# A change to a kernel

A Trainium2 kernel in raw Bass. Each change is traced through the code before it is run; then its result is given, and at the end why.

## The inputs

From the reference program:

~~~python
D_MODEL = 1024
BATCH = 1
SEQ = 128
DEPTH = 2
DEC_BATCH = 1
DEC_SEQ = 256
PAST_LEN = 128
GRID_W = 64
MIX_W = D_MODEL
NA_HEADS = 8
NA_HD = MIX_W // 2 // NA_HEADS
NA_W = NA_HEADS * NA_HD
NA_KH = 8
NA_KW = 16
NA_QCB = 16
NA_KCB = 32
CTX_QBLK = 128
GDN_HEADS = 4
GDN_DK = MIX_W // 2 // GDN_HEADS
GDN_DV = GDN_DK
GDN_W = GDN_HEADS * GDN_DV
CONV_K = 5
GDN_CHUNK = 64
ROPE_BASE = 10000.0
N_GROUPS = 4
EXP_PER_GROUP = 4
N_EXPERTS = N_GROUPS * EXP_PER_GROUP
TOP_K = 2
EXPERT_FF = D_MODEL // 2
EPS = 1e-6
N_IN = 3 * NA_W + 4 * GDN_W + 4 * GDN_HEADS
SPLITS = (NA_W, 2 * NA_W, 3 * NA_W, 3 * NA_W + 3 * GDN_W, 3 * NA_W + 4 * GDN_W, 3 * NA_W + 4 * GDN_W + 2 * GDN_HEADS)
kernel_name = "hybrid_na_gdn_hmoe_diffusion_step"
F32 = jnp.float32
~~~

The reference program's inputs, by name, type and shape:

~~~text
x_prompt: float32 [1, 128, 1024]
x_sample: float32 [1, 256, 1024]
c: float32 [1, 1024]
cache_k: float32 [1, 2, 128, 8, 64]
cache_v: float32 [1, 2, 128, 8, 64]
state_ssm: float32 [1, 2, 2, 4, 128, 128]
c_ctx: float32 [1024]
ada_w: float32 [2, 1024, 6144]
ada_b: float32 [2, 6144]
norm1_g: float32 [2, 1024]
norm2_g: float32 [2, 1024]
w_in: float32 [2, 1024, 3600]
w_out: float32 [2, 1024, 1024]
na_qn_g: float32 [2, 64]
na_kn_g: float32 [2, 64]
na_rpb: float32 [2, 8, 15, 31]
gdn_conv_w: float32 [2, 5, 1536]
gdn_a_log: float32 [2, 2, 4]
gdn_dt_bias: float32 [2, 2, 4]
gdn_norm_g: float32 [2, 128]
moe_w_rg: float32 [2, 1024, 4]
moe_b_rg: float32 [2, 4]
moe_w_re: float32 [2, 1024, 16]
moe_b_re: float32 [2, 16]
moe_w1: float32 [2, 16, 1024, 512]
moe_w3: float32 [2, 16, 1024, 512]
moe_w2: float32 [2, 16, 512, 1024]
~~~

## The kernel

This version passes the check below. Parts that the changes do not touch are left out, as marked.

~~~python
from contextlib import ExitStack
import concourse.bass as bass
import numpy as np
from concourse import mybir
ALU = mybir.AluOpType
ACT = mybir.ActivationFunctionType
F32 = mybir.dt.float32
BF16 = mybir.dt.bfloat16
I32 = mybir.dt.int32
U32 = mybir.dt.uint32
AX = mybir.AxisListType.X
P = 128
D = 1024
KC = D // P
CTX, LAT, PAST = 128, 256, 128
TOK = CTX + LAT
TILES = TOK // P
STREAM = [0, 1, 1]
DEPTH = 2
HEADS, HD = 8, 64
GRID_W, ROWS, NA_KW = 64, LAT // 64, 16
RPB_H, RPB_W = 15, 31
GH, GD = 4, 128
CONV = 5
N_IN = 3600
BA = 4 * GH
EXPERTS, GROUPS, PER = 16, 4, 4
# ... lines 28 to 30 left out
N_ADA, N_WIN, N_OUT = 12, 7, 2
EARLY = 4
# ... lines 33 to 36 left out
MOE_SLOTS = [0, 1, 2, 5, 3, 4]
STRIP, UNITS, QUAD = 32, 3, 4
CAPACITY = STRIP * UNITS
BATCHES = EXPERTS * UNITS // QUAD
UNITS_NA = TILES * HEADS
POINTS = UNITS_NA + 2
RULE_AT = 4
# ... lines 44 to 52 stand in the diff
        "ident": np.eye(P),
        "one": np.ones((P, 1)),
# ... lines 55 to 59 left out
    half = GD // 2
# ... lines 61 to 79 left out
    at, where, cols = 0, {}, []
# ... lines 81 to 86 left out
def pre_slabs():
    out = []
    for l in range(DEPTH):
        ada = [("ada", l, i) for i in range(EARLY, N_ADA)]
# ... lines 91 to 97 left out
    last = POINTS - 3
# ... lines 99 to 109 left out
    last = {r: max(s for s in range(UNITS) if r in quad_experts(s)) for r in range(QUAD)}
# ... lines 111 to 141 left out
    def __call__(self, sem, more=1):
# ... lines 143 to 146 left out
def heads(ap, n):
    return ap.unsqueeze(1).broadcast_to([ap.shape[0], n, ap.shape[1]])
def chunk(step, d):
    return (0, 1 + d, 2 - d)[step]
def flat(a):
    return a.rearrange("p h n -> p (h n)")
def program(nc, x_prompt, x_sample, c, cache_k, cache_v, state_ssm, c_ctx, ada_w, ada_b, norm1_g,
# ... lines 154 to 158 left out
    with ctx:
        def sb(name, shape, dt=F32):
            return ctx.enter_context(nc.sbuf_tensor(name, shape, dt))
        def sem(name):
            return ctx.enter_context(nc.semaphore(name))
        bank = [ctx.enter_context(nc.psum_tensor(f"bank{i}", [P, 512], F32)) for i in range(8)]
        tok_dram = nc.dram_tensor("tok_dram", [TOK, D], F32, kind="Internal").ap()
        raw_dram = nc.dram_tensor("raw_dram", [2, BLOCKS * MATS, BLOCK * BLOCK], F32, kind="Internal").ap()
        inv_dram = nc.dram_tensor("inv_dram", [2, 2, BLOCKS * MATS, BLOCK * BLOCK], F32, kind="Internal").ap()
        expert_dram = nc.dram_tensor("expert_dram", [(1 + OVER) * EXPERTS * CAP, D], F32, kind="Internal").ap()
        const = sb("const", list(tables.shape))
        ring = sb("ring", [P, PRE_SLOTS, SLAB])
# ... lines 171 to 177 left out
        w_ba = sb("w_ba", [P, DEPTH, KC, BA])
        w_rt = sb("w_rt", [P, DEPTH, KC, GROUPS + EXPERTS])
        b_rt = sb("b_rt", [P, DEPTH, GROUPS + EXPERTS])
        head_g = sb("head_g", [P, DEPTH, 2, HD])
        gdn_g = sb("gdn_g", [P, DEPTH, GD])
        gate_c = sb("gate_c", [P, DEPTH, 2, 8])
# ... lines 184 to 190 left out
        def tab(name):
            at, shape = where[name]
            size = int(np.prod(shape))
            flat = const[:, at:at + size]
            if len(shape) == 1:
                return flat
            names = "abcd"[:len(shape)]
            return flat.rearrange(f"p ({' '.join(names)}) -> p {' '.join(names)}",
                                  **{k: int(v) for k, v in zip(names, shape)})
        at_now = [0]
        def take(n, reset=None):
            if reset is not None:
                at_now[0] = reset
            at_now[0] += n
            assert at_now[0] <= ARENA, at_now[0]
            return arena[:, at_now[0] - n:at_now[0]]
# ... lines 207 to 214 left out
        v_sb = take(3 * 512).rearrange("p (t n) -> p t n", t=TILES)
        v_past = take(512)
        qT = take(4 * TOK).rearrange("p (h n) -> p h n", h=4)
        kT = take(4 * 512).rearrange("p (h n) -> p h n", h=4)
# ... lines 219 to 225 stand in the diff
        junk_c = take(768, 15360).rearrange("p (b t n) -> p b t n", b=2, t=TILES)
        CW = 2 + CTX + 2 + 2 + LAT + 2
        CO = CW - 4
        conv_in = take(2 * CW, 16384).rearrange("p (b n) -> p b n", b=2)
# ... lines 230 to 236 stand in the diff
        inv = work[:, 0:3072].rearrange("p (d m n) -> p d m n", d=2, m=MATS)
        inv_t = [work[:, a:a + 768].rearrange("p (m n) -> p m n", m=MATS) for a in (3072, 7168)]
# ... lines 239 to 246 left out
        k_end, state, v_new = by_head(sub_v), by_head(sub_x), by_head(sub_t)
# ... lines 248 to 288 left out
        choice = sm(96).rearrange("p (t c n) -> p t c n", t=TILES, c=2)
# ... lines 290 to 295 stand in the diff
        ada_full, ada_taken = sem("ada_full"), sem("ada_taken")
        slab_in = [sem(f"slab_in{i}") for i in range(PRE_SLOTS)]
        moe_in = [sem(f"moe_in{i}") for i in range(6)]
        c_exp, silu_c_ready = sem("c_exp"), sem("silu_c_ready")
        ss_ready, scale_ready = sem("ss_ready"), sem("scale_ready")
        x_half, x_ready = sem("x_half"), sem("x_ready")
        zn_ready = sem("zn_ready")
        past_in, kv_stored = sem("past_in"), sem("kv_stored")
        bias_in, bias_ready = [sem(f"bias_in{i}") for i in range(2)], sem("bias_ready")
        s_ready = sem("s_ready")
        pv_done, o_na_ready = sem("pv_done"), sem("o_na_ready")
        pads_ready, conv_ready, silu_ready = sem("pads_ready"), sem("conv_ready"), sem("silu_ready")
        gates_x, gates_e, gates_ready = sem("gates_x"), sem("gates_e"), sem("gates_ready")
        sq_ready, qr_ready, gq_normed = sem("sq_ready"), sem("qr_ready"), sem("gq_normed")
        zg_scaled = sem("zg_scaled")
        decay_rhs, decay_kept, gsum_ready, gexp_ready = map(sem, ("decay_rhs", "decay_kept", "gsum_ready", "gexp_ready"))
        raw_ready, raw_out, raw_in = sem("raw_ready"), sem("raw_out"), sem("raw_in")
        solved, solved_out, solved_in, zeroed = map(sem, ("solved", "solved_out", "solved_in", "zeroed"))
        pool_scaled = sem("pool_scaled")
        state_in, state_out = sem("state_in"), sem("state_out")
        osq_ready = sem("osq_ready")
        og_ready = sem("og_ready")
        tok_stored = sem("tok_stored")
        logits_full, router_x, router_e = sem("logits_full"), sem("router_x"), sem("router_e")
        routed, counted = sem("routed"), sem("counted")
        y_in = [sem(f"y_in{t}") for t in range(TILES)]
        combine_a, combine_b, combine_c = map(sem, ("combine_a", "combine_b", "combine_c"))
        out_stored = sem("out_stored")
        def expert_sems(tag):
# ... lines 325 to 330 left out
            s = {k: sem(f"{tag}_{k}") for k in names}
            s["gathered"] = [sem(f"{tag}_gathered{b}") for b in range(2)]
            s["y_stored"] = [sem(f"{tag}_y_stored{b}") for b in range(2)]
            return s
        es = expert_sems("moe")
        spare = [expert_sems(f"over{l}") for l in range(DEPTH)]
        spare_in = [[sem(f"over{l}_in{i}") for i in range(6)] for l in range(DEPTH)]
# ... lines 338 to 357 left out
        def arrived(eng, *name):
            eng.wait_ge(slab_in[pre_slot[name]], 16 * pre_turn[name])
        PHASES, LOADS, PLACE, TURN, HELD = expert_plan()
        slab_job = {}
        job = {}
        block = ctx.enter_context(nc.Block())
        @block.tensor
        def _(pe):
# ... lines 366 to 381 left out
            def mm(out, lhsT, rhs, start=True, stop=True):
                return nc.tensor.matmul(out, lhsT, rhs, start=start, stop=stop)
# ... lines 384 to 419 left out
            for l in range(DEPTH):
# ... lines 421 to 427 left out
                def gate_rows(which):
                    for s in range(2):
                        for half in range(2):
                            c0 = (2, 5)[which - 1] * KC + 4 * half
# ... lines 432 to 435 left out
                def transposed_norm(which, t0=0, t1=TILES):
                    for t in range(t0, t1):
                        pe.wait_ge(scale_ready, n(scale_ready))
                        for half in range(2):
# ... lines 440 to 443 left out
                            for q in range(4):
                                c0 = (4 * half + q) * P
                                last = mm(b[:, q * P:(q + 1) * P], x[:, t, c0:c0 + P], (diag1, diag2)[which - 1][:, t, :])
                            last.then_inc(for_act if half else for_dve, 1)
                def tile_in(which, t):
                    pe.wait_ge(dve_emptied, job["norm", l, which, t, 0])
                    pe.wait_ge(act_emptied, job["norm", l, which, t, 1])
                transposed_norm(1)
                def token_major(i, t):
# ... lines 453 to 457 left out
                    slab_job["win", l, i] = ("act", jobs["act"])
                def qk_cols(i, t):
                    pe.wait_ge(zn_ready, 6 * l + 3 * i + t + 1)
                    b = act_bank("qkT", l, i, t)
                    tr4(b, (z, z_k)[i][:, t, :]).then_inc(for_act, 1)
                arrived(pe, "win", l, 6)
# ... lines 464 to 470 stand in the diff
                        last = mm(b[:, t * BA:(t + 1) * BA], hT[:, k, t * P:(t + 1) * P], w_ba[:, l, k, :],
                                  k == 0, k == KC - 1)
                last.then_inc(for_dve, 1)
                def conv_cols(f):
                    pe.wait_ge(silu_ready, n(silu_ready))
                    b = act_bank("conv_back", l, f)
                    off = (0, CTX + 4, CTX + 4 + P)
                    for t in range(TILES):
                        last = tr(b[:, t * P:(t + 1) * P], conv_acc[:, f % 2, off[t]:off[t] + P])
                    last.then_inc(for_act, 1)
# ... lines 481 to 488 left out
                def decay_sums(j):
                    pe.wait_ge(decay_rhs, n(decay_rhs))
                    b = act_bank("dt", l, j)
                    mm(b[:], tab(("gt", "lt")[j % 2]), flat(decay_m[:, j % 2])).then_inc(for_act, 1)
                for f in range(12):
# ... lines 494 to 500 left out
                    for k in range(KC):
                        last = mm(b[:, 0:TOK], w[:, k, (f % 4) * P:(f % 4 + 1) * P], hT[:, k, :], k == 0, k == KC - 1)
# ... lines 503 to 505 left out
                        decay_sums(f - 5)
# ... lines 507 to 513 stand in the diff
                        b = act_bank("gT", l, t, s)
                        for h in range(GH):
                            last = tr(b[:, h * P:(h + 1) * P], gq[:, t, s, h, :])
                        last.then_inc(for_act, 1)
                def head_products(t):
                    pe.wait_ge(act_emptied, job["gT", l, t, 0])
                    for pair in range(2):
                        b = dve_bank("kkq", l, t, pair)
                        for i in range(2):
                            h = 2 * pair + i
                            last = mm(b[:, 256 * i:256 * i + 256], gT[:, t, h, 0, :], flat(gT[:, t, h]))
# ... lines 525 to 530 stand in the diff
                head_cols(1)
                token_major(0, 2)
                head_products(1)
                head_cols(2)
                arrived(pe, "win", l, 1)
# ... lines 536 to 551 left out
                tr4(b, k_past).then_inc(for_act, 1)
                units = [(t, h) for t in range(TILES) for h in range(HEADS)]
                def score(u):
                    t, h = units[u]
                    half = slice(64 * (h % 2), 64 * (h % 2) + 64)
                    keys = slice(0, P) if t == 0 else slice(P, 512)
                    b = act_bank("score", l, u)
# ... lines 559 to 566 stand in the diff
                    pe.wait_ge(act_emptied, job["score", l, u])
                    b = act_bank("probs", l, u)
# ... lines 569 to 571 left out
                def weigh(u):
                    t, h = units[u]
                    pe.wait_ge(act_emptied, job["probs", l, u])
# ... lines 575 to 581 left out
                def mixed_cols(ready, count, src, *name):
                    pe.wait_ge(ready, count)
                    tr4(act_bank(*name), src).then_inc(for_act, 1)
                def blocks(i):
                    return slice(BLOCK * i, BLOCK * (i + 1))
                low, high = slice(0, 64), slice(64, P)
                def pairs_first():
                    pe.wait_ge(solved_in, 16 * 14 * (l + 1))
                    b = dve_bank("y5", l)
                    for m in range(MATS):
                        c = blocks(m)
                        for g in (0, 2):
                            i, j = blocks(g), blocks(g + 1)
                            mm(b[j, c], inv[i, 0, m, j], inv_t[0][i, m, 0:BLOCK])
                            last = mm(b[i, c], inv[j, 1, m, i], inv_t[1][j, m, BLOCK:64])
# ... lines 597 to 728 left out
                pe.wait_ge(dve_emptied, job["mod_col", "ada", l, 11])
                gate_rows(1)
                gate_rows(2)
                for j in range(N_OUT):
                    arrived(pe, "wout", l, j)
                    w = wide(pre_slot["wout", l, j])
                    for t in range(TILES):
                        if j == 0:
                            pe.wait_ge(act_emptied, job["og", l, t])
                        b = dve_bank("wout", l, j, t)
                        for k in range(KC):
                            last = mm(b[:], hT[:, k, t * P:(t + 1) * P], w[:, k, :], k == 0, k == KC - 1)
                        last.then_inc(for_dve, 1)
                    slab_job["wout", l, j] = ("dve", jobs["dve"])
                transposed_norm(2, 0, 2)
# ... lines 744 to 749 stand in the diff
                    last.then_inc(logits_full, 1)
# ... lines 751 to 783 left out
                def up(b, j, s_, w):
                    for k in range(KC):
                        for u, (r, _) in enumerate(strips(s_)):
                            at = slice(STRIP * u, STRIP * (u + 1))
                            last = mm(b[at, :], xT_e[:, j, k, at], wide(w[r])[:, k, :], k == 0, k == KC - 1)
                    return last
                def down(half, j, s_, w):
                    for k in range(4):
                        for u, (r, _) in enumerate(strips(s_)):
                            at = slice(STRIP * u, STRIP * (u + 1))
# ... lines 794 to 837 left out
                def run_spare(s, slab_sems, again):
                    with pe.Fori(0, EXPERTS // QUAD) as q:
                        for s_ in range(UNITS):
                            n = q * UNITS + (again * BATCHES + s_)
                            r0 = quad_experts(s_)[0]
# ... lines 843 to 857 left out
                pe.wait_ge(act_emptied, jobs["act"])
# ... lines 859 to 867 left out
        def _(sp):
# ... lines 869 to 872 left out
            sp.dma_start(rows[0:120, 1, :], gdn_conv_w.rearrange("l t (f p) -> (l t f) p", p=P)).then_inc(rows_in, 16)
# ... lines 874 to 879 stand in the diff
                dst = slot(MOE_SLOTS[position]).rearrange("p (o k n) -> p o k n", o=1, k=src.shape[2])
                sp.dma_start(dst, src).then_inc(done, 16)
            def slab_done(name):
                who, no = slab_job[name]
                sp.wait_ge({"dve": for_dve, "act": for_act, "ada": ada_full}[who], no)
            def store_y(s, n, j, row):
                sp.wait_ge(s["y"], n * 2 + 2)
# ... lines 887 to 902 stand in the diff
                    sp.wait_ge(solved, l + 1)
                    for d in range(2):
# ... lines 905 to 922 stand in the diff
                    s = pre_slot[name]
                    if held_before(PRE[l], i):
                        slab_done(held_before(PRE[l], i))
                    elif l:
# ... lines 927 to 941 stand in the diff
                    s = MOE_SLOTS[PLACE[slab]]
# ... lines 943 to 976 left out
            for t in range(TILES):
                sp.wait_ge(x_ready, TILES * (2 * DEPTH - 1) + t + 1)
                dst = y_prompt[0] if t == 0 else y_sample[0, (t - 1) * P:t * P]
                sp.dma_start(dst, x[:, t, :]).then_inc(out_stored, 16)
            sp.wait_ge(out_stored, 16 * TILES)
            sp.wait_ge(kv_stored, 32 * DEPTH)
            sp.wait_ge(state_out, 32 * DEPTH)
            for b in range(2):
                sp.wait_ge(es["y_stored"][b], 16 * DEPTH * BATCHES // 2)
        @block.scalar
        def _(act):
# ... lines 988 to 996 left out
            act.wait_ge(consts_in, 16)
# ... lines 998 to 1014 stand in the diff
                n(ss_ready)
                f((junk1, junk2)[which - 1], x[:, t, half * 512:(half + 1) * 512], ACT.Square,
                  accum_out=ss[:, t, half:half + 1]).then_inc(ss_ready, 1)
            def modulated(l, which, t):
# ... lines 1019 to 1024 left out
                last.then_inc(act_emptied, 1)
            def gate_rows(l, which):
                for s in range(2):
                    dst = gate1[s] if which == 1 else gate2[:, s, :]
                    for half in range(2):
                        b = filled("gate", l, which, s, half)
                        f(dst[:, half * 512:(half + 1) * 512], b[:]).then_inc(act_emptied, 1)
            for l in range(DEPTH):
                for t in range(TILES):
                    if l:
                        act.wait_ge(x_ready, 6 * l - 2 + t)
                    elif t == 0:
                        act.wait_ge(x_in, 32)
# ... lines 1038 to 1041 left out
                def token_tile(which, t):
                    b = filled("win", l, which, t)
                    j = 3 * which + t
                    if which == 2:
                        f(v_sb[:, t, :], b[:]).then_inc(act_emptied, 1)
# ... lines 1047 to 1050 left out
                    f(sq[:, j % 2, :], b[:], ACT.Square).then_inc(act_emptied, 1)
                def qk_cols(which, t):
# ... lines 1053 to 1067 stand in the diff
                act.wait_ge(pads_ready, l + 1)
                def conv_silu(c):
                    act.wait_ge(conv_ready, 12 * l + c + 1)
                    f(conv_acc[:, c % 2, :], conv_acc[:, c % 2, :], ACT.Silu).then_inc(silu_ready, 1)
                def conv_back(c):
                    b = filled("conv_back", l, c)
                    if c < 8:
                        if c >= 2:
                            act.wait_ge(act_emptied, job["conv_back", l, c - 2])
                        for t in range(TILES):
                            last = f(junk_c[:, c % 2, t], b[:, t * P:(t + 1) * P], ACT.Square, accum_out=qss[:, t, c:c + 1])
                        if c == 7:
                            last.then_inc(sq_ready, 1)
                    f(gq[:, :, c // 4, c % 4, :], b[:, 0:TOK].rearrange("p (t n) -> p t n", t=TILES)).then_inc(act_emptied, 1)
                def decay_exp(j):
                    b = filled("dt", l, j)
                    f(flat(decays[:, j % 2, j // 2]), b[:], ACT.Exp).then_inc(act_emptied, 1)
                for c in range(12):
# ... lines 1086 to 1089 left out
                    f(conv_in[:, c % 2, CTX + 6:CTX + 6 + LAT], b[:, CTX:TOK]).then_inc(act_emptied, 1)
# ... lines 1091 to 1096 left out
                    if c == 1:
                        act.wait_ge(gates_x, l + 1)
                        link(f(gabs, gabs, ACT.Exp, scale=-1.0))
                        f(gabs, gabs, ACT.Ln, bias=one)
                        f(beta, ba[:, :, 0:8], ACT.Exp, scale=-1.0)
                        f(ea, gate_c[:, l, 0, :], ACT.Exp).then_inc(gates_e, 1)
                    if c == 5:
                        act.wait_ge(gsum_ready, l + 1)
# ... lines 1105 to 1117 stand in the diff
                token_tile(0, 2)
                head_cols(2)
# ... lines 1120 to 1126 left out
                qk_cols(1, 0)
                token_tile(2, 1)
# ... lines 1129 to 1137 stand in the diff
                    t, h = divmod(u, HEADS)
                    keys = CTX if t == 0 else LAT + PAST
                    b = filled("score", l, u)
                    act.wait_ge(s_ready, 24 * l + u + 1)
                    f(p_sb[:, u % 2, 0:keys], b[:, 0:keys], ACT.Exp, bias=neg_max[:, t, h:h + 1],
                      accum_out=row_sum[:, t, h:h + 1]).then_inc(act_emptied, 1)
                def probs_T(u):
# ... lines 1145 to 1148 left out
                    f(pT[:, u % 2, 0:keys], b[:, 0:keys]).then_inc(act_emptied, 1)
                def mixed_T(name, t, k0):
                    b = filled(name, l, t)
                    f(hT[:, k0:k0 + 4, t * P:(t + 1) * P], b[:].rearrange("p (k n) -> p k n", k=4)).then_inc(act_emptied, 1)
                def rule(k):
                    if k == 5:
# ... lines 1155 to 1158 left out
                        f(flat(o_acc[0]), b[:]).then_inc(act_emptied, 1)
                    elif k == 6:
                        for d in range(2):
# ... lines 1162 to 1165 left out
                            last.then_inc(act_emptied, 1)
# ... lines 1167 to 1179 left out
                for u in range(UNITS_NA):
                    if u + 1 < UNITS_NA:
# ... lines 1182 to 1189 stand in the diff
                gate_rows(l, 1)
# ... lines 1191 to 1201 left out
                for t in range(TILES):
                    for half in range(2):
                        b = filled("tok", l, t, half)
                        f(tok_sb[:, t, half * 512:(half + 1) * 512], b[:]).then_inc(act_emptied, 1)
# ... lines 1206 to 1245 left out
        def _(dve):
# ... lines 1247 to 1257 left out
            def tt(out, a, b, op=ALU.mult):
                return vec.tensor_tensor(out, a, b, op)
# ... lines 1260 to 1302 left out
            def ada_col(slab):
                _, layer, i = slab
                b = filled("mod_col", *slab)
                tt(mods[:, layer, 4 * i:4 * i + 4, :], b[:, 0:8].rearrange("p (q s) -> p q s", s=2),
                   over(cols[:, 0, 48 * layer + 4 * i:48 * layer + 4 * i + 4], 2), ALU.add).then_inc(dve_emptied, 1)
# ... lines 1308 to 1318 left out
            for l in range(DEPTH):
                mod = mods[:, l]
                plan = mixing_plan([name for name in PRE[l][EARLY if l == 0 else 0:] if name[0] == "ada"])
                def point(p):
                    _, rows_, cols_ = plan[p]
# ... lines 1324 to 1327 left out
                def modulated(which):
                    shift, scale = ((0, 1), (3, 4))[which - 1]
                    for t in range(TILES):
                        s = STREAM[t]
                        b = filled("norm", l, which, t, 0)
                        for k in range(4):
                            last = ts(hT[:, k, t * P:(t + 1) * P], b[:, k * P:(k + 1) * P],
                                      mod[:, scale * KC + k, s:s + 1], mod[:, shift * KC + k, s:s + 1],
                                      ALU.mult, ALU.add)
                        last.then_inc(dve_emptied, 1)
# ... lines 1338 to 1344 stand in the diff
                link(tt(ga, ba[:, :, 8:16], heads(gate_c[:, l, 1, :], TILES), ALU.add))
# ... lines 1346 to 1364 left out
                for c in range(12):
                    acc, src = conv_acc[:, c % 2, :], conv_in[:, c % 2, :]
                    dve.wait_ge(act_emptied, job["conv", l, c])
                    if c >= 2:
                        dve.wait_ge(for_act, job["conv_back", l, c - 2])
# ... lines 1370 to 1383 left out
                def qk_norm(j):
                    which, t = divmod(j, 3)
                    dst = (z, z_k)[which][:, t, :]
                    dst3 = dst.rearrange("p (h n) -> p h n", h=HEADS)
                    dve.wait_ge(act_emptied, job["win", l, which, t])
                    link(vec.reduce_sum(hss[:, j % 2, :], sq[:, j % 2, :].rearrange("p (h n) -> p h n", h=HEADS), AX))
                    inverse_root(hr[:, j % 2, :], hss[:, j % 2, :], 1.0 / HD)
                    link(tt(dst3, dst3, over(hr[:, j % 2, :], HD)))
                    stt(dst3, dst3, (HD ** -0.5, 1.0)[which], heads(head_g[:, l, which, :], HEADS),
                        ALU.mult, ALU.mult).then_inc(zn_ready, 1)
                def head_products(t):
# ... lines 1395 to 1408 left out
                    ts(n_exp[:, :, GH * t:GH * t + GH], gexp[:, :, 0, GH * t:GH * t + GH], -1.0).then_inc(raw_ready, 1)
                def substitution():
# ... lines 1411 to 1414 left out
                    link(vec.memset(sub_v[0:n_rows, 0:BLOCK * BLOCK:BLOCK + 1], 1.0))
                    for j in range(BLOCK - 2, 0, -1):
                        m = BLOCK - 1 - j
                        below = v3[:, 0:j, j + 1:BLOCK]
                        part = sub_x[0:n_rows, 0:j * m].rearrange("p (j m) -> p j m", j=j)
# ... lines 1420 to 1427 stand in the diff
                head_products(1)
                qk_norm(2)
                vec.memset(sub_v[32:64], 0.0)
# ... lines 1431 to 1437 stand in the diff
                    keys = CTX if t == 0 else LAT + PAST
                    dve.wait_ge(for_act, job["score", l, u])
# ... lines 1440 to 1662 left out
                for t in range(TILES + 1):
# ... lines 1664 to 1667 left out
                    if t:
                        dve.wait_ge(combine_c, 3 * l + t)
                        tt(x[:, t - 1, :], x[:, t - 1, :], y_first[:, t - 1, :], ALU.add).then_inc(x_ready, 1)
        @block.gpsimd
        def _(pool):
# ... lines 1673 to 1677 left out
            def tt(out, a, b, op=ALU.mult):
                return gp.tensor_tensor(out, a, b, op)
            pool.wait_ge(consts_in, 16)
            for l in range(DEPTH):
                if l:
                    pool.wait_ge(x_ready, 6 * l)
                pool.dma_start(k_past, cache_k[0, l].rearrange("s h d -> s (h d)")).then_inc(past_in, 16)
# ... lines 1685 to 1687 left out
                def decay_rows(j):
# ... lines 1689 to 1691 left out
                    tt(decay_m[:, d], heads(incl[d], GH), over(decay[:, t, 4 * d:4 * d + 4], P)).then_inc(decay_rhs, 1)
                def decay_masks(j):
                    t, d = divmod(j, 2)
                    pool.wait_ge(act_emptied, job["dt", l, j])
                    tt(decays[:, d, t], decays[:, d, t], heads(incl[d], GH)).then_inc(decay_kept, 1)
# ... lines 1697 to 1699 left out
                for j in range(6):
# ... lines 1701 to 1711 stand in the diff
                    if t:
# ... lines 1713 to 1715 left out
                        cos_, sin_ = (tab(k)[:, t - 1].unsqueeze(1).broadcast_to([P, 8, 2, 32]) for k in ("cos", "sin"))
# ... lines 1717 to 1721 left out
                        ins = tt(x2, turn[:, 2], turn[:, 0], ALU.add)
                    ins.then_inc(gq_normed, 1)
                pool.wait_ge(qr_ready, l + 1)
                pool.wait_ge(act_emptied, job["conv_back", l, 7])
                for t in range(TILES):
# ... lines 1727 to 1732 stand in the diff
                    tt(zg_t, zg_t, heads(gdn_g[:, l, :], GH)).then_inc(zg_scaled, 1)
                pool.wait_ge(zn_ready, 6 * l + 4)
# ... lines 1735 to 1743 stand in the diff
                        if step:
                            pool.wait_ge(for_dve, job["kv", l, step - 1, d])
# ... lines 1746 to 1758 stand in the diff
                pool.wait_ge(tok_stored, 48 * (l + 1))
                first, end = l * BATCHES, (l + 1) * BATCHES
                for n_ in range(first, end):
# ... lines 1762 to 1767 left out
                    pool.indirect_dma_start(
                        out=x_e[:, n_ % 2, :], out_offset=None, in_=tok_dram,
                        in_offset=bass.IndirectOffsetOnAxis(ap=idx[:, c_:c_ + 1], axis=0)).then_inc(es["gathered"][n_ % 2], 16)
# ... lines 1771 to 1819 left out
    for i, shape in enumerate(_OUTS):
# ... lines 1821 to 1824 left out
~~~

## The check

Each version is built for the chip and then run in the instruction-level simulator with its race detector on. The run must end, and the outputs must be finite and agree with the reference within bounds. A version can fail by a data race, a semaphore race, a deadlock, NaN or inf, wrong values, a read of memory that it has not written, or a refusal by the build. The simulator fills memory that was never written with NaN and refuses most reads of bytes that still belong to an earlier tile.

## Change 1, to the kernel above

~~~diff
--- before.py
+++ after.py
@@ -44,9 +44,10 @@
 BLOCK = 32
 BLOCKS = P // BLOCK
 MATS = TILES * GH
-N_SMALL = 3 * DEPTH + 7
+N_FIRST, N_SMALL = DEPTH + 2, 2 * DEPTH + 5
+BIAS_ROWS = ROWS + 2
 N_SCRAP = 1040
-ARENA = 19968
+ARENA = 20992
 def constants():
     t = np.arange(P)
     parts = {
@@ -219,7 +220,6 @@
         turn = take(1536, 11264).rearrange("p (b h a n) -> p b h a n", b=3, h=8, a=2)
         diag1 = take(TILES * P, 11264).rearrange("p (t n) -> p t n", t=TILES)
         junk1 = take(512)
-        bias = take(2 * 1024, 13312).rearrange("p (b h n) -> p b h n", b=2, h=4)
         z_k = take(3 * 512, 13312).rearrange("p (t n) -> p t n", t=TILES)
         sq = take(1024, 15360).rearrange("p (b n) -> p b n", b=2)
         p_sb = take(768, 15360).rearrange("p (b n) -> p b n", b=2)
@@ -230,7 +230,8 @@
         conv_acc = take(2 * CO).rearrange("p (b n) -> p b n", b=2)
         decay_m = take(1024, 18432).rearrange("p (b h n) -> p b h n", b=2, h=GH)
         weighed = take(2 * MATS * P, 16384).rearrange("p (d m n) -> p d m n", d=2, m=MATS)
-        k_past = take(512)
+        k_past = take(512, 14848)
+        bias = [take(4 * BIAS_ROWS * GRID_W, at).rearrange("p (h r n) -> p h r n", h=4, r=BIAS_ROWS) for at in (19456, 13312)]
         junk_g = k_past.rearrange("p (h n) -> p h n", h=GH)
         gate1 = [take(1024, 9728), take(1024, 12288)]
         work = ring[:, 0:3, :].rearrange("p s n -> p (s n)")
@@ -290,6 +291,7 @@
         chosen, place, shifted = smt(16), smt(16), smt(16)
         pair_f, t1 = sm(8), sm(1)
         consts_in, rows_in, weights_in, x_in = map(sem, ("consts_in", "rows_in", "weights_in", "x_in"))
+        gates_in = sem("gates_in")
         dve_step, act_step, pool_step = map(sem, ("dve_step", "act_step", "pool_step"))
         for_dve, dve_emptied = sem("for_dve"), sem("dve_emptied")
         for_act, act_emptied = sem("for_act"), sem("act_emptied")
@@ -464,7 +466,7 @@
                 for t in range(TILES):
                     tile_in(1, t)
                     token_major(6, t)
-                pe.wait_ge(weights_in, 16 * N_SMALL)
+                pe.wait_ge(gates_in, 16 * N_FIRST)
                 b = dve_bank("ba", l)
                 for t in range(TILES):
                     for k in range(KC):
@@ -507,7 +509,6 @@
                     if f >= 2:
                         conv_cols(f - 2)
                 conv_cols(10)
-                conv_cols(11)
                 def head_cols(t):
                     pe.wait_ge(gq_normed, 3 * l + t + 1)
                     for s in (1, 0):
@@ -525,6 +526,7 @@
                         last.then_inc(for_dve, 1)
                 arrived(pe, "win", l, 0)
                 token_major(0, 0)
+                conv_cols(11)
                 head_cols(0)
                 token_major(0, 1)
                 head_products(0)
@@ -559,8 +561,9 @@
                     last = mm(b[:, 0:keys.stop - keys.start], qT[half, h // 2, t * P:(t + 1) * P],
                               kT[half, h // 2, keys], True, t == 0)
                     if t:
-                        pe.wait_ge(bias_ready, 4 * l + 2 * (t - 1) + h // 4 + 1)
-                        last = mm(b[:, 0:LAT], tab("flip"), bias[:, h // 4, h % 4, :], False, True)
+                        pe.wait_ge(bias_ready, 2 * l + h // 4 + 1)
+                        r0 = BIAS_ROWS - ROWS if t == 1 else 0
+                        last = mm(b[:, 0:LAT], tab("flip"), flat(bias[h // 4][:, h % 4, r0:r0 + ROWS, :]), False, True)
                     last.then_inc(for_act, 1)
                 def probs_cols(u):
                     t, h = units[u]
@@ -744,6 +747,7 @@
                 pe.wait_ge(ada_taken, jobs["ada"])
                 def logits(t):
                     tile_in(2, t)
+                    pe.wait_ge(weights_in, 16 * N_SMALL)
                     for k in range(KC):
                         last = mm(bank[3][:, t * 20:(t + 1) * 20], hT[:, k, t * P:(t + 1) * P], w_rt[:, l, k, :],
                                   k == 0, k == KC - 1)
@@ -874,6 +878,24 @@
             sp.dma_start(rows[0:8, 2, :], c_ctx.rearrange("(k p) -> k p", p=P)).then_inc(rows_in, 16)
             sp.dma_start(rows[8:16, 2, :], c.rearrange("b (k p) -> (b k) p", p=P)).then_inc(rows_in, 16)
             sp.dma_start(const[:], tables).then_inc(consts_in, 16)
+            sp.dma_start(x[:, 0, :], x_prompt[0]).then_inc(x_in, 16)
+            sp.dma_start(x[:, 1:3, :], x_sample.rearrange("b (t p) n -> p (b t) n", p=P)).then_inc(x_in, 16)
+            def spread(out, vector, done):
+                sp.dma_start(out, vector.unsqueeze(0).broadcast_to([P] + list(vector.shape))).then_inc(done, 16)
+            def gate_weights():
+                spread(gate_c[:, :, 0, :], gdn_a_log.rearrange("l d h -> l (d h)"), gates_in)
+                spread(gate_c[:, :, 1, :], gdn_dt_bias.rearrange("l d h -> l (d h)"), gates_in)
+                for l in range(DEPTH):
+                    sp.dma_start(w_ba[:, l], w_in[l].rearrange("(k p) n -> p k n", p=P)[:, :, N_IN - BA:N_IN]).then_inc(gates_in, 16)
+            def small_weights():
+                spread(head_g[:, :, 0, :], na_qn_g, weights_in)
+                spread(head_g[:, :, 1, :], na_kn_g, weights_in)
+                spread(gdn_g[:], gdn_norm_g, weights_in)
+                spread(b_rt[:, :, 0:4], moe_b_rg, weights_in)
+                spread(b_rt[:, :, 4:20], moe_b_re, weights_in)
+                for l in range(DEPTH):
+                    sp.dma_start(w_rt[:, l, :, 0:4], moe_w_rg[l].rearrange("(k p) n -> p k n", p=P)).then_inc(weights_in, 16)
+                    sp.dma_start(w_rt[:, l, :, 4:20], moe_w_re[l].rearrange("(k p) n -> p k n", p=P)).then_inc(weights_in, 16)
             EXPERT_W = [w.rearrange("l e (k p) n -> p (l e) k n", p=P) for w in (moe_w1, moe_w3, moe_w2)]
             def put(position, m, e, done):
                 src = EXPERT_W[m][:, bass.ds(e, 1)]
@@ -887,16 +909,23 @@
                 dst = expert_dram.rearrange("(b r) n -> r b n", r=P)[:, bass.ds(row, 1)]
                 sp.dma_start(dst, y_e[:, j, :].unsqueeze(1)).then_inc(s["y_stored"][j], 16)
             for l in range(DEPTH):
+                def bias_rows(half):
+                    for row in range(2):
+                        for h in range(4):
+                            at = ((l * HEADS + 4 * half + h) * RPB_H + 5 - row) * RPB_W + NA_KW - GRID_W
+                            src = bass.AP(na_rpb.tensor, at, [[1, GRID_W], [RPB_W, BIAS_ROWS], [1, GRID_W]])
+                            sp.dma_start(bias[half][row * GRID_W:(row + 1) * GRID_W, h], src).then_inc(bias_in[half], 16)
                 def blocks_out():
-                    for t in range(TILES):
-                        sp.wait_ge(raw_ready, 3 * l + t + 1)
+                    for ts_ in ((0, 1), (2,)):
+                        sp.wait_ge(raw_ready, 3 * l + ts_[-1] + 1)
                         for d in range(2):
                             for b in range(BLOCKS):
                                 at = slice(BLOCK * b, BLOCK * (b + 1))
-                                r = MATS * b + GH * t
-                                sp.dma_start(raw_dram[d, r:r + GH].rearrange("m (j i) -> j m i", j=BLOCK),
-                                             inv[at, d, GH * t:GH * t + GH, at]).then_inc(raw_out, 16)
-                    sp.wait_ge(raw_out, 16 * 24 * (l + 1))
+                                m = slice(GH * ts_[0], GH * ts_[-1] + GH)
+                                r = slice(MATS * b + m.start, MATS * b + m.stop)
+                                sp.dma_start(raw_dram[d, r].rearrange("m (j i) -> j m i", j=BLOCK),
+                                             inv[at, d, m, at]).then_inc(raw_out, 16)
+                    sp.wait_ge(raw_out, 16 * 16 * (l + 1))
                     sp.dma_start(sub_v[0:48], raw_dram[0]).then_inc(raw_in, 16)
                     sp.dma_start(sub_x[64:112], raw_dram[1]).then_inc(raw_in, 16)
                 def blocks_back():
@@ -905,18 +934,14 @@
                         rows_ = slice(64 * d, 64 * d + 48)
                         for w, src in enumerate(((sub_v, sub_t), (sub_t, sub_v))[d]):
                             sp.dma_start(inv_dram[d, w], src[rows_]).then_inc(solved_out, 16)
-                    for d in range(2):
-                        sp.dma_start(state[:, d], state_ssm[0, l, d].rearrange("h k v -> k h v")).then_inc(state_in, 16)
                     sp.wait_ge(solved_out, 64 * (l + 1))
-                    sp.wait_ge(zeroed, 2 * (l + 1))
                     for d in range(2):
                         for b in range(BLOCKS):
                             at = slice(BLOCK * b, BLOCK * (b + 1))
-                            src = [inv_dram[d, w, MATS * b:MATS * (b + 1)].rearrange("m (j i) -> j m i", j=BLOCK) for w in range(2)]
-                            sp.dma_start(inv[at, d, :, at], src[0]).then_inc(solved_in, 16)
-                            if b != (3, 0)[d]:
-                                c0 = BLOCK * (b % 2)
-                                sp.dma_start(inv_t[d][at, :, c0:c0 + BLOCK], src[1]).then_inc(solved_in, 16)
+                            src = inv_dram[d, 0, MATS * b:MATS * (b + 1)].rearrange("m (j i) -> j m i", j=BLOCK)
+                            sp.dma_start(inv[at, d, :, at], src).then_inc(solved_in, 16)
+                    for d in range(2):
+                        sp.dma_start(state[:, d], state_ssm[0, l, d].rearrange("h k v -> k h v")).then_inc(state_in, 16)
                 for i, name in enumerate(PRE[l]):
                     if l and i == 0:
                         sp.wait_ge(y_in[TILES - 1], 32 * l)
@@ -927,15 +952,21 @@
                         sp.wait_ge(es["y_full"], 2 * BATCHES * l)
                     kind, layer, j = name
                     weights = {"ada": ada_w, "win": w_in, "wout": w_out}[kind]
-                    if (l, i) == (0, EARLY):
-                        sp.dma_start(x[:, 0, :], x_prompt[0]).then_inc(x_in, 16)
-                        sp.dma_start(x[:, 1:3, :], x_sample.rearrange("b (t p) n -> p (b t) n", p=P)).then_inc(x_in, 16)
                     src = weights[layer].rearrange("(k p) n -> p k n", p=P)[:, :, j * 512:(j + 1) * 512]
                     sp.dma_start(wide(s), src).then_inc(slab_in[s], 16)
+                    if name == ("win", 0, 3):
+                        gate_weights()
+                    if name == ("win", l, 5):
+                        bias_rows(0)
+                        if l == 0:
+                            small_weights()
                     if name == ("win", l, 2):
                         blocks_out()
                     if i == len(PRE[l]) - N_OUT - len([a for a in PRE[l][EARLY if l == 0 else 0:] if a[0] == "ada"]):
                         blocks_back()
+                        sp.wait_ge(act_emptied, job["qkT", l, 1, 2])
+                        sp.wait_ge(kv_stored, 32 * (l + 1))
+                        bias_rows(1)
                 def load(slab):
                     put(PLACE[slab], slab[1], l * EXPERTS + slab[0], moe_in[PLACE[slab]])
                 for slab, _ in LOADS[0:6]:
@@ -998,17 +1029,6 @@
             one = one_col
             act.wait_ge(dve_emptied, job["cols",])
             f(silu_c[:], cols[:, 2, 0:16], ACT.Exp, scale=-1.0).then_inc(c_exp, 1)
-            arrived(act, "ada", 0, 0)
-            for l in range(DEPTH):
-                act.dma_start(w_ba[:, l], w_in[l].rearrange("(k p) n -> p k n", p=P)[:, :, N_IN - BA:N_IN]).then_inc(weights_in, 16)
-                act.dma_start(w_rt[:, l, :, 0:4], moe_w_rg[l].rearrange("(k p) n -> p k n", p=P)).then_inc(weights_in, 16)
-                act.dma_start(w_rt[:, l, :, 4:20], moe_w_re[l].rearrange("(k p) n -> p k n", p=P)).then_inc(weights_in, 16)
-            for dst, src in (
-                    (b_rt[:, :, 0:4], moe_b_rg), (b_rt[:, :, 4:20], moe_b_re),
-                    (head_g[:, :, 0, :], na_qn_g), (head_g[:, :, 1, :], na_kn_g), (gdn_g[:], gdn_norm_g),
-                    (gate_c[:, :, 0, :], gdn_a_log.rearrange("l d h -> l (d h)")),
-                    (gate_c[:, :, 1, :], gdn_dt_bias.rearrange("l d h -> l (d h)"))):
-                act.dma_start(dst, src.unsqueeze(0).broadcast_to([P] + list(src.shape))).then_inc(weights_in, 16)
             def squares(l, which, t, half):
                 if n.seen.get(ss_ready.name):
                     act.wait_ge(ss_ready, n.seen[ss_ready.name])
@@ -1053,15 +1073,6 @@
                     b = filled("qkT", l, which, t)
                     dst = (qT, kT)[which]
                     f(dst[:, :, t * P:(t + 1) * P], b[:].rearrange("p (h n) -> p h n", h=4)).then_inc(act_emptied, 1)
-                def bias_lot(lot):
-                    t, h4 = 1 + lot // 2, lot % 2
-                    for row in range(2):
-                        q_row = 2 * (t - 1) + row
-                        for h in range(4):
-                            at = ((l * HEADS + 4 * h4 + h) * RPB_H + 7 - q_row) * RPB_W + NA_KW - GRID_W
-                            src = bass.AP(na_rpb.tensor, at, [[1, GRID_W], [RPB_W, ROWS], [1, GRID_W]])
-                            dst = bias[row * GRID_W:(row + 1) * GRID_W, h4, h, :].rearrange("p (r n) -> p r n", r=ROWS)
-                            act.dma_start(dst, src).then_inc(bias_in[h4], 16)
                 for t in range(TILES):
                     b = filled("win", l, 6, t)
                     f(zg[:, t, :], b[:], ACT.Silu).then_inc(act_emptied, 1)
@@ -1105,13 +1116,13 @@
                         f(gexp, gexp, ACT.Exp).then_inc(gexp_ready, 1)
                 conv_back(10)
                 conv_silu(11)
-                conv_back(11)
                 def head_cols(t):
                     for s in (1, 0):
                         b = filled("gT", l, t, s)
                         f(gT[:, t, :, 1 - s, :], b[:].rearrange("p (h n) -> p h n", h=GH)).then_inc(act_emptied, 1)
-                act.wait_ge(act_emptied, job["conv_back", l, 11])
+                act.wait_ge(act_emptied, job["conv_back", l, 10])
                 token_tile(0, 0)
+                conv_back(11)
                 head_cols(0)
                 token_tile(0, 1)
                 head_cols(1)
@@ -1129,9 +1140,6 @@
                 qk_cols(1, 1)
                 token_tile(2, 2)
                 qk_cols(1, 2)
-                act.wait_ge(kv_stored, 32 * (l + 1))
-                bias_lot(0)
-                bias_lot(1)
                 b = filled("past", l)
                 f(kT[:, :, TOK:512], b[:].rearrange("p (h n) -> p h n", h=4)).then_inc(act_emptied, 1)
                 def probs(u):
@@ -1182,8 +1190,6 @@
                         probs(u + 1)
                     rule(u - 1 - RULE_AT)
                     probs_T(u)
-                    if u in (10, 14):
-                        bias_lot(2 + (u - 10) // 4)
                     if u > 2 and u % 8 == 2:
                         mixed_T("o_na", u // 8 - 1, 0)
                 mixed_T("o_na", 2, 0)
@@ -1338,7 +1344,7 @@
                 token_scales(l, 1, 0, TILES)
                 modulated(1)
                 if l == 0:
-                    dve.wait_ge(weights_in, 16 * N_SMALL)
+                    dve.wait_ge(gates_in, 16 * N_FIRST)
                 b = filled("ba", l)
                 vec.tensor_copy(ba, b[:, 0:48].rearrange("p (t n) -> p t n", t=TILES)).then_inc(dve_emptied, 1)
                 dve.wait_ge(dve_emptied, job["ba", l])
@@ -1420,8 +1426,12 @@
                         link(tt(part, v3[:, 0:j, j:j + 1].broadcast_to([n_rows, j, m]),
                                 v3[:, j:j + 1, j + 1:BLOCK].broadcast_to([n_rows, j, m])))
                         link(tt(below, below, part, ALU.add))
+                        if j == BLOCK // 2:
+                            qk_norm(5)
                     vec.tensor_copy(t3_, v3.rearrange("p j i -> p i j")).then_inc(solved, 1)
                 dve.wait_ge(gexp_ready, l + 1)
+                if l == 0:
+                    dve.wait_ge(weights_in, 16 * N_SMALL)
                 qk_norm(0)
                 head_products(0)
                 qk_norm(1)
@@ -1431,7 +1441,6 @@
                 head_products(2)
                 qk_norm(3)
                 qk_norm(4)
-                qk_norm(5)
                 substitution()
                 def maxima(u):
                     t, h = divmod(u, HEADS)
@@ -1701,11 +1710,10 @@
                     if j + 2 < 6:
                         decay_rows(j + 2)
                     decay_masks(j)
-                def mask_bias(lot):
-                    h4 = lot % 2
-                    pool.wait_ge(bias_in[h4], 128 * (2 * l + lot // 2 + 1))
-                    lot_bias = bias[:, h4].rearrange("p h (r n) -> p (h r) n", r=ROWS)
-                    tt(lot_bias, lot_bias, heads(tab("window"), 4 * ROWS), ALU.add).then_inc(bias_ready, 1)
+                def mask_bias(half):
+                    pool.wait_ge(bias_in[half], 128 * (l + 1))
+                    rows_ = bias[half].rearrange("p h r n -> p (h r) n")
+                    tt(rows_, rows_, heads(tab("window"), 4 * BIAS_ROWS), ALU.add).then_inc(bias_ready, 1)
                 def lengths_and_turn(t):
                     qk = gq[:, t, 0:2].rearrange("p s h d -> p (s h) d")
                     ins = tt(qk, qk, over(qr[:, t, :], GD))
@@ -1727,6 +1735,8 @@
                     lengths_and_turn(t)
                 for d in range(2):
                     gp.memset(inv_t[d], 0.0).then_inc(zeroed, 1)
+                if l == 0:
+                    pool.wait_ge(weights_in, 16 * N_SMALL)
                 for t in range(TILES):
                     pool.wait_ge(act_emptied, job["win", l, 6, t])
                     zg_t = zg[:, t, :].rearrange("p (h n) -> p h n", h=GH)
@@ -1735,9 +1745,7 @@
                 pool.dma_start(new_k[0, l].rearrange("s h d -> s (h d)"), z_k[:, 0, :]).then_inc(kv_stored, 16)
                 pool.wait_ge(act_emptied, job["win", l, 2, 0])
                 pool.dma_start(new_v[0, l].rearrange("s h d -> s (h d)"), v_sb[:, 0, :]).then_inc(kv_stored, 16)
-                pool.wait_ge(kv_stored, 32 * (l + 1))
                 mask_bias(0)
-                mask_bias(1)
                 def keys_at_end(step):
                     for d in range(2):
                         t = chunk(step, d)
@@ -1746,13 +1754,18 @@
                         tt(k_end[:, d], gq[:, t, 1], over(gexp[:, d, 2, GH * t:GH * t + GH], GD)).then_inc(pool_scaled, 1)
                 pool.wait_ge(gexp_ready, l + 1)
                 pool.wait_ge(solved_out, 64 * (l + 1))
+                for d in range(2):
+                    for b in range(BLOCKS):
+                        if b != (3, 0)[d]:
+                            at, c0 = slice(BLOCK * b, BLOCK * (b + 1)), BLOCK * (b % 2)
+                            src = inv_dram[d, 1, MATS * b:MATS * (b + 1)].rearrange("m (j i) -> j m i", j=BLOCK)
+                            pool.dma_start(inv_t[d][at, :, c0:c0 + BLOCK], src).then_inc(solved_in, 16)
                 keys_at_end(0)
+                mask_bias(1)
                 keys_at_end(1)
                 for d in range(2):
                     pool.wait_ge(dve_emptied, job["kv", l, 0, d])
                     pool.dma_start(new_state[0, l, d].rearrange("h k v -> k h v"), state_c[:, d]).then_inc(state_out, 16)
-                mask_bias(2)
-                mask_bias(3)
                 for t in range(TILES):
                     pool.wait_ge(act_emptied, job["tok", l, t, 1])
                     pool.dma_start(tok_dram[t * P:(t + 1) * P, :], tok_sb[:, t, :]).then_inc(tok_stored, 16)
~~~

### Trace

1. The diff, in order.
- Constants: `N_FIRST`=4, `N_SMALL`=9, `BIAS_ROWS`=6, `ARENA` 20992.
- Arena: one `bias` becomes two 1536-column buffers at 19456 and 13312; `k_past` (with `junk_g`) moves to 14848.
- New semaphore `gates_in`. PE and DVE wait on it for `ba`; `weights_in` waits move to `logits`, DVE before `qk_norm(0)`, and Pool before `zg`.
- PE and ACT: `conv_cols(11)`/`conv_back(11)` move behind tile (0,0).
- Score: `bias_ready` counts 2 per layer, with row window `r0`.
- SP: takes the x, gate and small loads and `bias_rows`; `blocks_out` goes in 2 groups; `blocks_back` loses the `zeroed` wait and the `inv_t` loads; state loads come later.
- ACT loses its DMAs. DVE: `qk_norm(5)` moves inside `substitution`.
- Pool: `mask_bias(half)`, `kv_stored` wait removed, six `inv_t` DMAs added.

2. Arena numbers. `take(1536, 19456)` ends at 20992 = `ARENA`. `decay_m` and `weighed` both end at 19456. `bias[1]` is 13312..14848, exactly `z_k`; `k_past` is 14848..15360, and `sq` starts at 15360. No printed buffer meets `k_past`. Growth is 4 KiB per partition; the SBUF total cannot be formed, because allocations are left out.

3. Counts of the small loads. `gate_weights` issues 2 spreads + 2 `w_ba` = 4, so 64 = 16*`N_FIRST`. `small_weights` issues 5 + 4 = 9, so 144. Every target has a wait: `w_ba` on PE, `gate_c` on DVE (ACT reads it after `gates_x` from DVE), `head_g` and `b_rt` on DVE, `gdn_g` on Pool, `w_rt` in `logits`. The x loads still give `x_in` 32. Could SP fail to reach ("win",0,3) before PE waits for the gates? Nothing printed makes that slab depend on the `ba` matmul; the exact slab order is left out.

4. Bias addressing. Partition row r starts at table row 5-r. With t=1, `r0`=2 gives 7-r, the old 7-`q_row`. With t=2, `r0`=0 gives 5-r, the old 7-(2+r). Highest element: (15*15+5)*31-48 = 7082, plus 63+155+63 = 7363, below 7440. Lowest: 4*31-48 = 76. Values and bounds agree. The rhs is [P, 4*64] = 256 columns. The mask broadcasts over 24 rows, matching (h r).

5. Bias semaphores. Each half gets 2*4 = 8 DMAs = 128; Pool waits 128, then 256. `bias_ready` is 1, 2 in layer 0 and 3, 4 in layer 1; PE waits 2l+1 and 2l+2. These agree.

6. Does `bias[1]` overwrite live `z_k`? SP first waits `act_emptied` at `job["qkT", l, 1, 2]`, so the last transpose has been read, and `kv_stored` 32(l+1), so the `new_k` store has finished reading. That replaces Pool's removed wait. In layer 1, `bias_rows(0)` follows SP's `y_in` wait, past all layer 0 scores.

7. Moved conv tile. PE runs token (0,0), `conv_cols(11)`, `head_cols(0)`; ACT runs `token_tile(0,0)`, `conv_back(11)`, `head_cols(0)`. The job order matches. `sq` overlays `junk_c`, which only c<8 writes; the wait on `conv_back` 10 covers it. `conv_back(11)` writes the v part of `gq`, which `head_cols` does not read.

8. `qk_norm(5)` at j=16. The loop runs j=30..1, so it fires once. Could `raw_in` depend on it? `raw_ready` needs only `head_products(2)`, which DVE issues earlier. SP's later wait on the last `qkT` needs win slabs 0 to 2, already issued. No cycle is found. `blocks_out`: (8 DMAs)*2 groups = 16, so `raw_out` 256 per layer is right.

9. State load. `state` is `sub_x`; SP has waited `solved`, so DVE is finished with `sub_x`. Pool writes `k_end` = `sub_v` only after `solved_out`. Closed.

10. `inv_t`. `solved_in`: SP 2*4 = 8, Pool 2*3 = 6, total 14, matching PE's `16 * 14 * (l + 1)`. Who orders these writes after the zero fill? The fill is `gp.memset(inv_t[d], 0.0).then_inc(zeroed, 1)` over all partitions. The old SP loader had `sp.wait_ge(zeroed, 2 * (l + 1))`; that line went and no printed wait on `zeroed` remains. The new writer is `pool.dma_start(inv_t[d][at, :, c0:c0 + BLOCK], src)`.

11. Can another Pool wait stand in for it? Between memset and DMA, Pool waits `weights_in`, `win` 6 and `win` 2 on `act_emptied`, `zn_ready`, `bias_in[0]`, `gexp_ready` and `solved_out`. To help, one must descend from a Pool compute increment issued at or after the memset: `zeroed`, `zg_scaled`, `bias_ready`. `solved_out` comes from SP DMAs after DVE's `solved`, which rests on raw blocks, `gexp` and `qk_norm`; Pool feeds these through `decay_kept` and `gq_normed`, issued before the memset. SP's `kv_stored` wait stands after its `solved_out` wait. No printed link reaches past the memset.

12. Does the shared Pool queue order them? The Trainium skill's GPSIMD page says completion gates only what waits on the instruction's semaphore and does not hold back the next Pool instruction; eight cores finish separately. The DMA page says the issuing sequencer makes any semaphore wait and the SDMA engines merely consume their queues. The transfer is therefore not ordered behind the memset of the same bytes. This kernel also guards same-engine overwrites: ACT waits `job["conv_back", l, c - 2]` before reusing `junk_c`. First pair, d=0, b=0: memset of `inv_t[0]` columns 3072..3840 against the DMA into partitions 0..31 of the low 32 columns of each matrix. PE's reads of the zeros also lost their ordering through `solved_in`, since `solved_in` stood on that wait.

13. Weighing. Counts, bias rows, overlays and job order close. The unordered pair is the memset of `inv_t` and the Pool DMA into it. In time the memset ends long before, so values would likely be right; a detector that goes by ordering should report it in layer 0. The doubt is whether the detector credits Pool program order, or an unseen line waits on `zeroed`. The forecast is a data race on `inv_t`.

Verdict before the run: it fails with a data race (chance of passing: 36 in 100).

### Result

The version failed with a data race.

~~~text
RaceCondition: Single-core race (core 0)
WRITE(ring) without proper synchronization with prior op WRITE(ring) which is Pool instruction #36, but this WRITE is only synchronized with Pool instructions through #35. The current op is SDMA packets on SWDGE queue 0 (qPoolDynamic) engines 0,1,2,3,4,5,6,7,8,9,10,11,12,13,14,15 (#4 on engine 0).
Prior Instruction I-14513 :  PL Memset out=[dt.float32@ring_set+3072:[[20480, 128], [1, 768]]] mode=Const constant=0  update:S[zeroed]++1
Current Instruction I-14530 :  PL DMACopy wait:S[solved_out]>=64 out=[dt.float32@ring_set+3072:[[20480, 32], [64, 12], [1, 32]]] in=[dt.float32@inv_dram_set+49152:[[32, 32], [1024, 12], [1, 32]]] queue=qPoolDynamic mode=Copy oob_is_err=True cce_op=AluOpType.bypass single_packet=False ant_dge_precooked=False  update:S[solved_in]+=16
~~~

## Why change 1 failed

Another version passed the same check. Against the failing version:

~~~diff
--- before.py
+++ after.py
@@ -313,6 +313,7 @@
         decay_rhs, decay_kept, gsum_ready, gexp_ready = map(sem, ("decay_rhs", "decay_kept", "gsum_ready", "gexp_ready"))
         raw_ready, raw_out, raw_in = sem("raw_ready"), sem("raw_out"), sem("raw_in")
         solved, solved_out, solved_in, zeroed = map(sem, ("solved", "solved_out", "solved_in", "zeroed"))
+        solved_t_in = sem("solved_t_in")
         pool_scaled = sem("pool_scaled")
         state_in, state_out = sem("state_in"), sem("state_out")
         osq_ready = sem("osq_ready")
@@ -589,7 +590,8 @@
                     return slice(BLOCK * i, BLOCK * (i + 1))
                 low, high = slice(0, 64), slice(64, P)
                 def pairs_first():
-                    pe.wait_ge(solved_in, 16 * 14 * (l + 1))
+                    pe.wait_ge(solved_in, 16 * 8 * (l + 1))
+                    pe.wait_ge(solved_t_in, 16 * 6 * (l + 1))
                     b = dve_bank("y5", l)
                     for m in range(MATS):
                         c = blocks(m)
@@ -1754,12 +1756,13 @@
                         tt(k_end[:, d], gq[:, t, 1], over(gexp[:, d, 2, GH * t:GH * t + GH], GD)).then_inc(pool_scaled, 1)
                 pool.wait_ge(gexp_ready, l + 1)
                 pool.wait_ge(solved_out, 64 * (l + 1))
+                pool.wait_ge(zeroed, 2 * (l + 1))
                 for d in range(2):
                     for b in range(BLOCKS):
                         if b != (3, 0)[d]:
                             at, c0 = slice(BLOCK * b, BLOCK * (b + 1)), BLOCK * (b % 2)
                             src = inv_dram[d, 1, MATS * b:MATS * (b + 1)].rearrange("m (j i) -> j m i", j=BLOCK)
-                            pool.dma_start(inv_t[d][at, :, c0:c0 + BLOCK], src).then_inc(solved_in, 16)
+                            pool.dma_start(inv_t[d][at, :, c0:c0 + BLOCK], src).then_inc(solved_t_in, 16)
                 keys_at_end(0)
                 mask_bias(1)
                 keys_at_end(1)
~~~

Pool fills `inv_t` with `gp.memset(inv_t[d], 0.0).then_inc(zeroed, 1)` and later loads blocks into the same bytes with `pool.dma_start(inv_t[d][at, :, c0:c0 + BLOCK], src)`. The change deleted SP's `sp.wait_ge(zeroed, 2 * (l + 1))` and gave the moved loads no such wait. The message names the first pair. Both writes start at ring+3072; the memset covers 12 × 64 = 768 columns on 128 partitions, the DMA 12 runs of 32 columns on 32 partitions. Source offset 49152 = 48 × 1024 is `inv_dram[0, 1]`. The DMA's printed wait is `solved_out` ≥ 64, and the message says the write is synchronized with Pool only through #35; the memset is #36.

The deciding rule is the message's: being earlier on Pool's queue does not order a Pool compute write before a Pool-issued DMA write. The GPSIMD page agrees: completion gates only what waits on the instruction's semaphore.

In hunk 3, `pool.wait_ge(zeroed, 2 * (l + 1))` waits for both memsets' completion, so it cures the fault. Renaming the increment to `solved_t_in` does not order this pair.

On a chip a late memset share would zero loaded blocks. Many Pool instructions and the `solved_out` chain lie between, so actual harm is unclear; not run.

The trace in hindsight. Steps 10 to 12 decided it: the lost `zeroed` wait, the search for another ordering chain, and the refusal to credit Pool's queue order. The named first pair, with columns 3072..3840 and partitions 0..31, matches the message. The result settles step 13's doubt whether the detector credits program order, and "through #35" bears out step 11's finding that no wait reaches the memset. The recounts of 4, 9, 14, 256, 7363 and 76 hold. Step 3 and the slab order in step 8 rested on left-out lines. Step 12's remark on PE's reads of the zeros, and step 13's "ends long before", are not shown by any run.

To carry over. When DMA loads move from one issuing queue to the queue whose engine pre-fills the destination, check that a wait that covers the fill's completion, or an explicit drain, still stands before the loads; being earlier on the Pool queue does not supply that order.
